# A change to a kernel

A Trainium2 kernel in raw Bass. Each change is traced through the code before it is run; then its result is given, and at the end why.

## The inputs

From the reference program:

~~~python
D_MODEL = 1024
BATCH = 1
SEQ = 1024
DEPTH = 2
DEC_BATCH = 8
DEC_SEQ = 4
PAST_LEN = 2048
PAGE_SIZE = 128
HEAD_DIM = 64
A_HEADS = 8
A_WIDTH = A_HEADS * HEAD_DIM
A_PATTERNS = ((128, 1), (512, 4), (2048, 16))
A_WIN_MAX = 2048
B_HEADS = 4
B_DK = 64
B_DV = 128
B_WIDTH = B_HEADS * B_DV
B_CHUNK = 128
ROPE_BASE = 10000.0
GN_EPS = 1e-5
C_HEADS = 16
C_KV_HEADS = 2
C_WIDTH = C_HEADS * HEAD_DIM
C_KV_WIDTH = C_KV_HEADS * HEAD_DIM
CMP_LEN = 32
CMP_STRIDE = 16
CMP_HIDDEN = 256
SEL_BLOCK = 64
SEL_TOPK = 16
SEL_FORCE = 1e9
C_WINDOW = 512
Q_BLOCK = 128
N_EVEN = (DEPTH + 1) // 2
N_ODD = DEPTH // 2
EVEN_SPLITS = (A_WIDTH, A_WIDTH, A_WIDTH, A_WIDTH, B_HEADS * B_DK, B_HEADS * B_DK, B_WIDTH, B_WIDTH)
D_IN_EVEN = 4 * A_WIDTH + 2 * B_HEADS * B_DK + 2 * B_WIDTH
D_MIX_EVEN = A_WIDTH + B_WIDTH
ODD_SPLITS = (C_WIDTH, C_KV_WIDTH, C_KV_WIDTH, C_KV_WIDTH, C_KV_WIDTH, C_KV_WIDTH, C_KV_WIDTH, 3 * C_HEADS, C_WIDTH)
D_MIX_ODD = C_WIDTH
RMS_EPS = 1e-6
~~~

The reference program's inputs, by name, type and shape:

~~~text
x_prompt: float32 [1, 1024, 1024]
x_sample: float32 [8, 4, 1024]
cache_a_k: float32 [1, 8, 2048, 8, 64]
cache_a_v: float32 [1, 8, 2048, 8, 64]
state_ret: float32 [1, 8, 4, 64, 128]
cache_c_kcmp: float32 [1, 160, 128, 2, 64]
cache_c_vcmp: float32 [1, 160, 128, 2, 64]
cache_c_ksel: float32 [1, 160, 128, 2, 64]
cache_c_vsel: float32 [1, 160, 128, 2, 64]
cache_c_kwin: float32 [1, 8, 512, 2, 64]
cache_c_vwin: float32 [1, 8, 512, 2, 64]
page_table: int32 [8, 16]
even_norm: float32 [1, 1024]
even_w_in: float32 [1, 1024, 3584]
even_w_out: float32 [1, 1024, 1024]
odd_norm: float32 [1, 1024]
odd_w_in: float32 [1, 1024, 2864]
odd_w_out: float32 [1, 1024, 1024]
cmp_pos_k: float32 [1, 32, 64]
cmp_w1_k: float32 [1, 2048, 256]
cmp_w2_k: float32 [1, 256, 64]
cmp_pos_v: float32 [1, 32, 64]
cmp_w1_v: float32 [1, 2048, 256]
cmp_w2_v: float32 [1, 256, 64]
final_norm: float32 [1024]
~~~

## The kernel

This version passes the check below. Parts that the changes do not touch are left out, as marked.

~~~python
import concourse.bass as bass
from concourse import mybir
import numpy as np
import math
# ... lines 5 to 10 stand in the diff
AX = mybir.AxisListType.X
P = 128
D = 1024
T = 1024
NT = T // P
NB, NJ = 8, 4
NS = NB * NJ
ROWS = T + NS
HD = 64
PAST = 2048
PAGE = 128
NPOOL = 160
SCALE = HD ** -0.5
BIG = 1e30
EPS_RMS, EPS_GN = 1e-6, 1e-5
# ... lines 26 to 31 stand in the diff
NPS = PAST // 16
NCS = NPS - 1
NSL = 33
CH = 256
STR = 96
AK = 4 * P + 4 * STR + NJ
def _constants():
    cols, parts = {}, []
    def put(name, a):
        a = np.asarray(a, np.float64).reshape(np.asarray(a).shape[0], -1)
        full = np.zeros((P, a.shape[1]), np.float32)
        full[:a.shape[0]] = a
        at = sum(x.shape[1] for x in parts)
        parts.append(full)
        cols[name] = (at, at + a.shape[1])
# ... lines 47 to 70 left out
    put("same", ((row // 32 == row.T // 32) & (row % NJ == row.T % NJ)).astype(float))
# ... lines 72 to 82 left out
    k3, q3 = np.arange(NS)[:, None, None], np.arange(NS)[None, None, :]
    put("intra_s", np.where((q3 >= k3) & (q3 // NJ == k3 // NJ), np.exp(lg[h3] * np.maximum(q3 - k3, 0)), 0.0) * SCALE)
    js = np.arange(NS)[:, None] % NJ
    put("qdec_s", np.exp(lg[h] * (js + 1.0)))
    put("kdec_s", np.exp(lg[h] * (NJ - 1.0 - js)) * SCALE)
    m3, t3 = np.arange(NB // 2)[None, :, None], np.arange(NS)[None, None, :]
    put("qmask_s", (t3 // NJ == 2 * m3 + p[:, :, None] // HD).astype(float))
    put("kmask_s", (np.arange(NS)[:, None] // NJ == np.arange(NB)[None, :]).astype(float))
    freqs = (10000.0 ** (-np.arange(32) / 32.0)).astype(np.float32)
    tok = np.concatenate([np.arange(T), np.zeros(P)]).reshape(NT + 1, P)
    tok[NT, :NS] = PAST + np.arange(NS) % NJ
    ang = (tok.astype(np.float32)[:, :, None] * freqs[None, None, :]).astype(np.float64)
    trig = np.stack([np.cos(ang), np.sin(ang)], axis=2).astype(np.float32)
    return np.concatenate(parts, axis=1), cols, trig, lg
CONST, COLS, TRIG, LOG_G = _constants()
def gemm_tiles():
    return [(t, P if t < NT else NS) for t in range(NT + 1)]
def next_round(nc, sems):
    nums = sorted(s.num for s in sems)
    first = nums[0]
    for at, num in enumerate(nums):
        if at + 1 == len(nums) or nums[at + 1] != num + 1:
            nc.sync.sem_clear(range(first, num + 1))
            first = nums[at + 1] if at + 1 < len(nums) else None
    nc.all_engine_barrier()
class Phase(ExitStack):
    def __init__(self, nc):
        super().__init__()
        self.nc, self.semaphores = nc, []
    def semaphore(self, name):
        s = self.enter_context(self.nc.semaphore(name))
        self.semaphores.append(s)
        return s
    def __exit__(self, *error):
        if error[0] is None:
# ... lines 118 to 132 stand in the diff
        z = sb("z", [P, 2, D])
        y = sb("y", [P, 2, D])
        g = sb("g", [P, D])
        stat = sb("stat", [P, 2, 4])
        tps = [ctx.enter_context(nc.psum_tensor(f"{dst[0].tensor.name}_tps{b}", [P, KD, P], F32)) for b in range(2)]
        acc = [ctx.enter_context(nc.psum_tensor(f"{dst[0].tensor.name}_acc{b}", [P, 512], F32)) for b in range(3)]
        gain_in = sem("gain_in")
        loaded = [sem(f"loaded{b}") for b in range(2)]
        squares = [sem(f"squares{b}") for b in range(2)]
        means = [sem(f"means{b}") for b in range(2)]
        roots = [sem(f"roots{b}") for b in range(2)]
        inverses = [sem(f"inverses{b}") for b in range(2)]
# ... lines 145 to 151 stand in the diff
        product = [sem(f"product{b}") for b in range(3)]
        evacuated = [sem(f"evacuated{b}") for b in range(3)]
        stored = [sem(f"stored{b}") for b in range(3)]
        n_loads = 1 if kind == "norm" else 1 + len(gates)
        def all_tiles(e, step):
            with e.Fori(0, NT // 2) as i:
# ... lines 158 to 163 stand in the diff
                for b in range(3):
                    sp.sem_inc(stored[b], 16)
                if kind == "norm":
                    sp.dma_start(g[:, :], gain.partition_broadcast(P)).then_inc(gain_in, 16)
                def load(u, b, rows, n):
                    sp.wait_ge(rows_ready[b], u + 1)
                    sp.dma_start(x[0:n, b, :], rows(src)).then_inc(loaded[b], 16)
                    if kind == "gate":
                        at = 0
                        for c0, c1 in gates[1:]:
                            sp.dma_start(z[0:n, b, at:at + c1 - c0], rows(gates[0])[:, c0:c1]).then_inc(loaded[b], 16)
                            at += c1 - c0
                all_tiles(sp, load)
                def store(i, t, n):
                    k = i * 3 + t // 3
# ... lines 179 to 191 stand in the diff
                    store(n_chunks - 1, t, n)
                for b in range(3):
                    sp.wait_ge(stored[b], 16 * (3 * n_chunks + 1))
            @block.scalar
            def _(act):
                def stats(u, b, rows, n):
                    if kind == "gate":
                        act.wait_ge(loaded[b], (u + 1) * (16 * (len(gates))))
                        nc.scalar.activation(z[0:n, b, :], z[0:n, b, :], ACT.Silu).then_inc(squares[b], 1)
                    else:
                        act.wait_ge(loaded[b], (u + 1) * 16)
                        nc.scalar.activation(z[0:n, b, :], x[0:n, b, :], ACT.Square,
                                             accum_out=stat[0:n, b, 0:1]).then_inc(squares[b], 1)
                        act.wait_ge(means[b], u + 1)
# ... lines 206 to 227 stand in the diff
                    dve.wait_ge(gain_in, 16)
                def rows_of(u, b, rows, n):
                    if kind == "gate":
                        dve.wait_ge(squares[b], u + 1)
                        dve.wait_ge(loaded[b], (u + 1) * (16 * (len(gates))))
                        dve.wait_ge(turned[b], u + 1)
                        nc.vector.tensor_tensor(y[0:n, b, :], x[0:n, b, :], z[0:n, b, :], ALU.mult).then_inc(rows_ready[b], 1)
                        return
                    dve.wait_ge(squares[b], u + 1)
                    nc.vector.tensor_scalar(stat[0:n, b, 1:2], stat[0:n, b, 0:1], 1.0 / D, EPS_RMS, ALU.mult, ALU.add).then_inc(means[b], 1)
                    dve.wait_ge(roots[b], u + 1)
                    nc.vector.reciprocal(stat[0:n, b, 3:4], stat[0:n, b, 2:3]).then_inc(inverses[b], 1)
                    dve.wait_ge(inverses[b], u + 1)
                    dve.wait_ge(turned[b], u + 1)
                    nc.vector.scalar_tensor_tensor(out=y[0:n, b, :], in0=x[0:n, b, :], scalar=stat[0:n, b, 3:4],
                                                   in1=g[0:n, :], op0=ALU.mult, op1=ALU.mult).then_inc(rows_ready[b], 1)
                for b in range(2):
# ... lines 245 to 263 stand in the diff
                    pe.sem_inc(turned[b], 1)
                def turn(u, b, rows, n):
                    pe.wait_ge(rows_ready[b], u + 2)
                    pe.wait_ge(yT_written[b], u + 1)
                    for k in range(KD):
                        last = nc.tensor.transpose(tps[b][:, k, 0:n], y[0:n, b, k * P:(k + 1) * P], ident[0:n, 0:n])
                    last.then_inc(turned[b], 1)
# ... lines 271 to 287 stand in the diff
        x = ctx.enter_context(nc.sbuf_tensor("fn_x", [P, NT + 1, D], F32))
        sq = ctx.enter_context(nc.sbuf_tensor("fn_sq", [P, D], F32))
        g = ctx.enter_context(nc.sbuf_tensor("fn_g", [P, D], F32))
        stat = ctx.enter_context(nc.sbuf_tensor("fn_stat", [P, 4, NT + 1], F32))
        loaded = [ctx.semaphore(f"fn_loaded{t}") for t in range(NT + 1)]
        gain_in = ctx.semaphore("fn_gain_in")
        squares = ctx.semaphore("fn_squares")
        means = ctx.semaphore("fn_means")
        roots = ctx.semaphore("fn_roots")
        inverses = ctx.semaphore("fn_inverses")
        normed = ctx.semaphore("fn_normed")
        stored = ctx.semaphore("fn_stored")
        cleared = ctx.semaphore("fn_cleared")
        with nc.Block() as block:
            @block.sync
            def _(sp):
                sp.dma_start(g[:, :], gain.partition_broadcast(P)).then_inc(gain_in, 16)
                for t, n in gemm_tiles():
                    fr = src[0][t * P:t * P + n, :] if t < NT else src[1]
                    sp.dma_start(x[0:n, t, :], fr).then_inc(loaded[t], 16)
                for t, n in gemm_tiles():
                    sp.wait_ge(normed, t + 1)
                    to = dst[0][t * P:t * P + n, :] if t < NT else dst[1]
                    sp.dma_start(to, x[0:n, t, :]).then_inc(stored, 16)
                sp.wait_ge(stored, 16 * (NT + 1))
            @block.scalar
            def _(act):
                act.wait_ge(cleared, 1)
                for t, n in gemm_tiles():
# ... lines 317 to 323 left out
            def _(dve):
                nc.vector.memset(stat[:, 0, :], 1.0).then_inc(cleared, 1)
                dve.wait_ge(squares, NT + 1)
                nc.vector.tensor_scalar(stat[:, 1, :], stat[:, 0, :], 1.0 / D, EPS_RMS, ALU.mult, ALU.add).then_inc(means, 1)
# ... lines 328 to 331 left out
                for t, n in gemm_tiles():
                    nc.vector.scalar_tensor_tensor(out=x[0:n, t, :], in0=x[0:n, t, :], scalar=stat[0:n, 3, t:t + 1],
                                                   in1=g[0:n, :], op0=ALU.mult, op1=ALU.mult).then_inc(normed, 1)
def attend_prompt(nc, con, kind, h, mix, n_pairs, kcmp=None, vcmp=None):
    sparse = kind == "sparse"
    NBR = 3 if sparse else 1
    n_rounds = n_pairs // 2
    with Phase(nc) as ctx:
        def sb(name, shape, dt=F32):
            return ctx.enter_context(nc.sbuf_tensor(f"{kind}_{name}", shape, dt))
        def sem(name):
            s = ctx.semaphore(f"{kind}_{name}")
            sems.append(s)
            return s
# ... lines 346 to 348 left out
        q_ac = [sb(f"q_ac{b}", [P, 2, 2, T], BF16) for b in range(2)]
        k_abc = [sb(f"k_abc{b}", [P, 2, 3, T], BF16) for b in range(1 if sparse else 2)]
        rest = [sb(f"rest{b}", [P, 512]) for b in range(2)]
        v_sb = [sb(f"v{b}", [P, 2, NT, HD]) if sparse else sb(f"v{b}", [P, NT, P]) for b in range(1 if sparse else 2)]
        pr = [sb(f"pr{b}", [P, T]) for b in range(2)]
# ... lines 354 to 359 left out
        if sparse:
            k_all = sb("k_all", [P, 2, 2, 3, T], BF16)
# ... lines 362 to 371 left out
        ps_s = [ctx.enter_context(nc.psum_tensor(f"{kind}_ps_s{b}", [P, T], F32)) for b in range(2)]
        ps_t = [ctx.enter_context(nc.psum_tensor(f"{kind}_ps_t{b}", [P, 4 * P], F32)) for b in range(2)]
        ps_o = [ctx.enter_context(nc.psum_tensor(f"{kind}_ps_o{b}", [P, 512], F32)) for b in range(2)]
        loaded = [sem("loaded_first"), sem("loaded_second")]
        k_loaded = [sem("k_loaded_sel"), sem("k_loaded_win")]
        copied_act, copied_dve, copied_pool = sem("copied_act"), sem("copied_dve"), sem("copied_pool")
        cut_first, cut_rest, cut_second, cut_done = sem("cut_first"), sem("cut_rest"), sem("cut_second"), sem("cut_done")
        gate_exp, gate_ready = sem("gate_exp"), sem("gate_ready")
        scores_ready, max_ready, probs_ready = sem("scores_ready"), sem("max_ready"), sem("probs_ready")
        turned = sem("turned")
        bank_free = [sem("bank_free0"), sem("bank_free1")]
        group_used, out_ready, stored, dve_step = sem("group_used"), sem("out_ready"), sem("stored"), sem("dve_step")
        kc_step, vc_loaded = sem("kc_step"), sem("vc_loaded")
        hp = h[0].rearrange("(t p) c -> p t c", p=P)
        def load_pair(sp, i, b, s):
            q0 = QC if sparse else QA
            todo = []
            for e in range(2):
                for dup in range(2):
                    todo.append((q_in[:, :, e, dup, :], hp[:, :, bass.ds(i * P + (q0 + e * HD), HD)]))
                    if not sparse:
                        todo.append((k_in[:, :, e, dup, :], hp[:, :, bass.ds(i * P + (KA + e * HD), HD)]))
            if sparse:
                todo.append((gl_in[:, :, :], hp[:, :, bass.ds(i * 6 + GL, 6)]))
            else:
                todo.append((v_sb[b][:, :, :], hp[:, :, bass.ds(i * P + VA, P)]))
# ... lines 398 to 412 left out
        width = [2 * 64 if blocks is None else P * len(blocks) for *_, blocks in jobs]
        groups = []
        of_job = []
        for n, w in enumerate(width):
# ... lines 417 to 420 left out
        last_group = {(j[0] * NT + j[1]): of_job[n][-1] for n, j in enumerate(jobs)}
        last_of_pair = [max(g for t, g in last_group.items() if t < NT), len(groups) - 1]
        by_act, busy_act, busy_dve = [], 0.0, 0.0
        for n, w in enumerate(width):
            busy_act += (2 if jobs[n][4] is None else 1) * 250 + w * 1.04
# ... lines 426 to 440 left out
        for n in range(len(jobs)):
            if n + 1 < len(jobs):
                steps.append(("exp", n + 1))
            for g in of_job[n]:
                steps += [("turn", g), ("take", g)]
                if pending is not None:
# ... lines 447 to 463 left out
        def parts_of(unit, b):
            what, e, x = unit
            cols = slice(x * 512, x * 512 + 512)
            if what == "q":
                return q_ac[b][:, e, 0, cols], None, q_ac[b][:, e, 1, cols]
            k = k_abc[b] if not sparse else k_all[:, b]
            return k[:, e, 0, cols], k[:, e, 1, cols], k[:, e, 2, cols]
# ... lines 471 to 473 left out
        def cut_dve(dve, unit, b, src, c, free):
# ... lines 475 to 477 left out
            nc.vector.scalar_tensor_tensor(out=rest[c % 2][:, :], in0=src, scalar=-SCALE if unit[0] == "q" else 1.0,
                                           in1=parts_of(unit, b)[0], op0=ALU.mult, op1=ALU.subtract).then_inc(free, 1)
        def cut_pool(pool, unit, b, c, free, n_free):
            pool.wait_ge(free, n_free)
            first, second, third = parts_of(unit, b)
            lo, hi = slice(0, HD), slice(HD, P)
            if unit[0] == "q":
# ... lines 485 to 488 left out
                nc.gpsimd.tensor_tensor(third[hi], rest[c % 2][hi, :], first[hi], ALU.subtract).then_inc(cut_done, 1)
            else:
# ... lines 491 to 494 left out
                nc.gpsimd.tensor_tensor(third[lo], rest[c % 2][lo, :], second[lo], ALU.subtract).then_inc(cut_done, 1)
            pool.wait_ge(cut_done, c + 1)
        def cut_pe(pe, unit, to, src=None):
            what, e, x = unit
            src = (q_in if what == "q" else k_in) if src is None else src
# ... lines 500 to 506 left out
        with nc.Block() as block:
            @block.sync
            def _(sp):
                n = load_pair(sp, 0, 0, loaded[0])
                if sparse:
# ... lines 512 to 515 left out
                    for m, (kcol, vcol) in enumerate(((KS, VS), (KW, VW))):
# ... lines 517 to 527 left out
            def _(pe):
                pe.wait_ge(loaded[0], 16 * N_LOADS)
                for c, (unit, b) in enumerate(first_cuts):
# ... lines 531 to 539 left out
            def _(act):
                if sparse:
# ... lines 542 to 544 left out
                    nc.scalar.copy(kc_all[:, :, 0, :], kc_in[:, :, :]).then_inc(kc_step, 1)
                for c, (unit, b) in enumerate(first_cuts):
                    cut_act(act, unit, b, ps_t[c % 2][:, :], c + 1, c)
            @block.vector
            def _(dve):
                if sparse:
                    dve.wait_ge(gate_exp, 1)
                    nc.vector.tensor_scalar(gate_den[0][:, :, :], gate_e[:, :, :], 1.0, None, ALU.add).then_inc(gate_ready, 1)
                    dve.wait_ge(gate_ready, 1)
                    dve.wait_ge(kc_step, 1)
                    nc.vector.tensor_tensor(kc_rest[:, :, :], kc_in[:, :, :], kc_all[:, :, 0, :], ALU.subtract).then_inc(kc_step, 1)
# ... lines 556 to 559 left out
                    nc.vector.tensor_tensor(kc_all[0:HD, :, 2, :], kc_rest[0:HD, :, :], kc_all[0:HD, :, 1, :], ALU.subtract).then_inc(kc_step, 1)
                    dve.wait_ge(kc_step, 4)
                for c, (unit, b) in enumerate(first_cuts):
                    cut_dve(dve, unit, b, ps_t[c % 2][:, :], c, bank_free[c % 2])
            @block.gpsimd
            def _(pool):
                for c, (unit, b) in enumerate(first_cuts):
# ... lines 567 to 569 left out
        with nc.Fori(0, n_rounds) as i:
            with nc.Block() as block:
                group_of_round = i // 2 if sparse else 0
                @block.sync
                def _(sp):
                    load_pair(sp, i * 2 + 1, 1, loaded[0])
                    for tt in range(2 * NT):
# ... lines 577 to 584 left out
                        sp.dma_start(mix[t * P:(t + 1) * P, bass.ds((i * 2 + b) * P, P)],
                                     o_sb[b][:, t, :, :].rearrange("p e d -> p (e d)")).then_inc(stored, 16)
                    sp.wait_ge(loaded[0], 16 * N_LOADS)
                    sp.wait_ge(loaded[1], 16 * N_LOADS)
                    sp.wait_ge(stored, 16 * 2 * NT)
# ... lines 590 to 593 left out
                def _(pool):
                    if sparse:
                        nc.gpsimd.tensor_copy(kc[:, :, :], kc_all[:, bass.ds(group_of_round, 1), :, :].rearrange("p g x c -> p (g x) c"))
                        nc.gpsimd.tensor_copy(vc[:, :], vc_all[:, bass.ds(group_of_round, 1), :].rearrange("p g d -> p (g d)")).then_inc(copied_pool, 1)
# ... lines 598 to 603 left out
                def take(eng, copy, g):
# ... lines 605 to 609 left out
                    rows = NCB if jobs[n][4] is None else P
                    w = 2 * P if jobs[n][4] is None else w
                    copy(prT[g % 3][0:rows, 0:w], ps_t[nb][0:rows, 0:w]).then_inc(bank_free[nb], 1)
                @block.scalar
                def _(act):
                    if sparse:
                        nc.scalar.copy(v_sb[0][:, 0, :, :], v_all[:, 0, :, bass.ds(group_of_round, 1), :].rearrange("p t g d -> p t (g d)"))
                        nc.scalar.copy(v_sb[0][:, 1, :, :], v_all[:, 1, :, bass.ds(group_of_round, 1), :].rearrange("p t g d -> p t (g d)")).then_inc(copied_act, 1)
                    for what, x in steps:
                        if what == "exp":
# ... lines 620 to 627 left out
                            if blocks is None:
# ... lines 629 to 638 left out
                        elif what == "take" and by_act[x]:
                            take(act, nc.scalar.copy, x)
# ... lines 641 to 649 left out
                def _(dve):
# ... lines 651 to 656 left out
                    def maximum(n):
# ... lines 658 to 662 left out
                        if blocks is None:
# ... lines 664 to 667 left out
                        else:
                            if n >= 2:
                                dve.wait_ge(turned, place["turn", of_job[n - 2][-1]] + 1)
                            nc.vector.tensor_tensor_reduce(
                                out=pr[n % 2][:, 0:width[n]], in0=s[:, 0:width[n]],
                                in1=con("abias")[:, (NT - 1 - t) * P:], scale=1.0, scalar=3e38, op0=ALU.add, op1=ALU.min,
                                accum_out=nmax[:, n % 2, 0:1]).then_inc(max_ready, 1)
                    def finish(tt):
# ... lines 676 to 679 left out
                        if sparse:
# ... lines 681 to 686 left out
                            nc.vector.tensor_reduce(o_sb[b][:, t, :, :], part[:, :, :].rearrange("p (e b) d -> p e d b", b=3),
                                                    AX, ALU.add).then_inc(out_ready, 1)
# ... lines 689 to 693 left out
                    if sparse:
                        nc.vector.tensor_copy(k_abc[0][:, :, :, :], k_all[:, bass.ds(group_of_round, 1), :, :, :].rearrange(
                            "p g m x t -> p (g m) x t")).then_inc(copied_dve, 1)
                    for what, x in steps:
# ... lines 698 to 703 left out
                        elif what == "cut":
# ... lines 705 to 708 left out
                            if sparse and x[1] == len(units) - 1:
                                dve.wait_ge(gate_exp, x[0] + 1)
                                nc.vector.tensor_scalar(gate_den[1 - x[0]][:, :, :], gate_e[:, :, :], 1.0, None, ALU.add).then_inc(gate_ready, 1)
                                dve.wait_ge(gate_ready, x[0] + 1)
                @block.tensor
                def _(pe):
# ... lines 715 to 723 left out
                    def scores(n):
# ... lines 725 to 731 left out
                        if blocks is None:
# ... lines 733 to 739 left out
                        for c0 in range(0, width[n], 512):
# ... lines 741 to 749 left out
                            for x, (m0, mask) in enumerate(masks):
                                last = nc.tensor.matmul(s[:, m0:m0 + P], con.ident16, mask, start=False, stop=x == len(masks) - 1)
                        last.then_inc(scores_ready, 1)
                    def turn(g):
# ... lines 754 to 757 left out
                        if jobs[n][4] is None:
# ... lines 759 to 769 left out
                    def times_v(g):
# ... lines 771 to 777 left out
                        if blocks is None:
# ... lines 779 to 801 left out
def retain(nc, con, h, mix, trig, state_out, state_in=None):
    sample = state_in is not None
    name = "ret_s" if sample else "ret"
    R = NS if sample else P
    n_rounds = 1 if sample else NT
    with Phase(nc) as ctx:
        def sb(nm, shape, dt=F32):
            return ctx.enter_context(nc.sbuf_tensor(f"{name}_{nm}", shape, dt))
        def sem(nm):
            s = ctx.semaphore(f"{name}_{nm}")
            sems.append(s)
            return s
# ... lines 814 to 821 left out
        kdm = sb("kdm", [NS, BH, NB, HD]) if sample else None
        n_t = 8 if sample else 6
        xT = sb("xT", [P, n_t, R])
        qdm = sb("qdm", [P, BH, NB // 2, NS]) if sample else None
# ... lines 826 to 834 left out
        ps_o = ctx.enter_context(nc.psum_tensor(f"{name}_ps_o", [P, o_banks, 512], F32))
# ... lines 836 to 839 left out
        zeroed = ctx.semaphore(f"{name}_zeroed")
        loaded, rotated, decayed, turned, xT_ready, masked, a_raw, a_ready = (
            sem(n) for n in "loaded rotated decayed turned xT_ready masked a_raw a_ready".split())
        update_ready, o_acc, state_new, var_ready, root_ready, out_ready, stored, dve_step = (
            sem(n) for n in "update_ready o_acc state_new var_ready root_ready out_ready stored dve_step".split())
        def load(sp, i, s):
            if sample:
                sp.dma_start(x[:, :], h[1][:, QB:QB + D]).then_inc(s, 16)
                sp.dma_start(cs[:, :, :], trig[NT, 0:NS]).then_inc(s, 16)
# ... lines 849 to 853 left out
            sp.dma_start(x[:, :], h[0][bass.ds(i * P, P), QB:QB + D]).then_inc(s, 16)
            sp.dma_start(cs[:, :, :].rearrange("p a f -> p (a f)"),
                         trig[bass.ds(i, 1)].rearrange("t p a f -> p (t a f)")).then_inc(s, 16)
# ... lines 857 to 867 left out
        def round_(i):
            with nc.Block() as block:
                @block.sync
                def _(sp):
# ... lines 872 to 876 left out
                    to = mix[T:ROWS, 512:D] if sample else mix[bass.ds(i * P, P), 512:D]
                    sp.dma_start(to, o[:, :, :].rearrange("p h e -> p (h e)")).then_inc(stored, 16)
                    if not sample:
                        sp.wait_ge(loaded, 32)
                    sp.wait_ge(stored, 16)
                @block.vector
                def _(dve):
# ... lines 884 to 895 left out
                    link(nc.vector.tensor_tensor(qk[:, :, 0, :], m1[:, :, :], m2[:, :, :], ALU.subtract))
                    nc.vector.tensor_tensor(m1[:, :, :], x1, sin, ALU.mult)
                    link(nc.vector.tensor_tensor(m2[:, :, :], x2, cos, ALU.mult))
                    nc.vector.tensor_tensor(qk[:, :, 1, :], m1[:, :, :], m2[:, :, :], ALU.add).then_inc(rotated, 1)
# ... lines 900 to 907 left out
                    if sample:
                        dve.wait_ge(decayed, 1)
                        for hh in range(BH):
                            last = nc.vector.tensor_tensor(kdm[:, hh, :, :], kd[:, hh, :].unsqueeze(1).broadcast_to([NS, NB, HD]),
                                                           con("kmask_s").unsqueeze(2).broadcast_to([NS, NB, HD]), ALU.mult)
# ... lines 913 to 915 left out
                    if sample:
                        dve.wait_ge(xT_ready, 1)
                        for hh in range(BH):
                            last = nc.vector.tensor_tensor(qdm[:, hh, :, :], xT[:, 4 + hh, :].unsqueeze(1).broadcast_to([P, NB // 2, NS]),
                                                           con("qmask_s").rearrange("p (m t) -> p m t", t=NS), ALU.mult)
# ... lines 921 to 927 left out
                    for hh in range(BH):
                        if sample:
                            u = ps_u[:, hh, :].rearrange("p (m v) -> p m v", v=BDV)
                            last = nc.vector.scalar_tensor_tensor(out=st[:, :, hh, :], in0=st[:, :, hh, :],
                                                                  scalar=float(np.exp(LOG_G[hh] * NJ)), in1=u,
                                                                  op0=ALU.mult, op1=ALU.add)
                        else:
                            half, m = slice(hh % 2 * HD, hh % 2 * HD + HD), hh // 2
                            last = nc.vector.scalar_tensor_tensor(out=st[half, m, :], in0=st[half, m, :],
                                                                  scalar=float(np.exp(LOG_G[hh] * P)),
                                                                  in1=ps_u[half, 0, m * BDV:(m + 1) * BDV],
                                                                  op0=ALU.mult, op1=ALU.add)
# ... lines 940 to 947 left out
                    link(nc.vector.tensor_reduce(mean0, po, AX, ALU.add))
                    link(nc.vector.tensor_scalar(mean[:, 0, :], mean[:, 0, :], 1.0 / BDV, None, ALU.mult))
                    link(nc.vector.tensor_tensor(o4, po, mean_b, ALU.subtract))
                    link(nc.vector.tensor_tensor(sq[:, :, :], o[:, :, :], o[:, :, :], ALU.mult))
                    link(nc.vector.tensor_reduce(mean[:, 1, :], sq[:, :, :], AX, ALU.add))
                    nc.vector.tensor_scalar(mean[:, 1, :], mean[:, 1, :], 1.0 / BDV, EPS_GN, ALU.mult, ALU.add).then_inc(var_ready, 1)
# ... lines 954 to 962 left out
                def _(pe):
# ... lines 964 to 973 left out
                    for hh in range(BH):
                        half, m = slice(hh % 2 * HD, hh % 2 * HD + HD), hh // 2
# ... lines 976 to 982 left out
                    for hh in range(BH):
                        half, m = slice(hh % 2 * HD, hh % 2 * HD + HD), hh // 2
                        acc = ps_o[0:R, 0, hh * BDV:(hh + 1) * BDV] if sample else ps_o[:, hh % 2, m * BDV:(m + 1) * BDV]
                        nc.tensor.matmul(acc, a[:, hh, :], v[:, hh, :], start=True, stop=False)
                        if sample:
                            for q in range(NB // 2):
                                last = nc.tensor.matmul(acc, qdm[:, hh, q, :], st[:, q, hh, :], start=False, stop=q == NB // 2 - 1)
                        else:
                            last = nc.tensor.matmul(acc, xT[half, 4 + m, :], st[half, m, :], start=False, stop=True)
                    last.then_inc(o_acc, 1)
                    for hh in range(BH):
                        half, m = slice(hh % 2 * HD, hh % 2 * HD + HD), hh // 2
# ... lines 995 to 1025 left out
def attend_samples_dilated(nc, con, h_s, cache_k, cache_v, mix):
    with Phase(nc) as ctx:
        def sb(nm, shape, dt=F32):
            return ctx.enter_context(nc.sbuf_tensor(f"ds_{nm}", shape, dt))
        def sem(nm):
            s = ctx.semaphore(f"ds_{nm}")
            sems.append(s)
            return s
# ... lines 1034 to 1049 left out
        ps_o = ctx.enter_context(nc.psum_tensor("ds_ps_o", [32, 512], F32))
        first_k, first_v, q_loaded, q_zero, q_turned, q_placed = (
            ctx.semaphore(f"ds_{n}") for n in "first_k first_v q_loaded q_zero q_turned q_placed".split())
        k_in, v_in, q_ready, turned, copied_act, copied_dve, scores_ready, max_ready, probs_ready = (
            sem(n) for n in "k_in v_in q_ready turned copied_act copied_dve scores_ready max_ready probs_ready".split())
        probs_turned, probsT_ready, o_ready, inverse, part_ready, out_ready, stored = (
            sem(n) for n in "probs_turned probsT_ready o_ready inverse part_ready out_ready stored".split())
        copied = [copied_act, copied_dve]
        def load(sp, n, cache, w, st, new, col, s):
# ... lines 1059 to 1063 left out
            sp.dma_start(new[:, :], h_s[bass.ds(n * NJ, NJ), col:col + 512]).then_inc(s, 16)
# ... lines 1065 to 1091 left out
        with nc.Fori(0, NB) as n:
            with nc.Block() as block:
                @block.sync
                def _(sp):
# ... lines 1096 to 1100 left out
                    for hh in range(8):
                        sp.dma_start(mix[bass.ds(T + n * NJ, NJ), hh * HD:(hh + 1) * HD],
                                     o[hh * NJ:(hh + 1) * NJ, :]).then_inc(stored, 16)
                    sp.wait_ge(k_in, 48)
                    sp.wait_ge(v_in, 48)
                    sp.wait_ge(stored, 16 * 8)
# ... lines 1107 to 1148 left out
                def _(dve):
                    nc.vector.tensor_copy(q_cur[:, :], q_all[:, bass.ds(n, 1), :].rearrange("p n c -> p (n c)")).then_inc(q_ready, 1)
# ... lines 1151 to 1153 left out
                    nc.vector.tensor_tensor_reduce(out=pr[:, :], in0=ps_s[:, 0:AK], in1=con("asbias"), scale=1.0, scalar=3e38,
                                                   op0=ALU.add, op1=ALU.min, accum_out=stat[:, 0:1]).then_inc(max_ready, 1)
# ... lines 1156 to 1165 left out
                    nc.vector.tensor_reduce(o[:, :], part[:, :, :].rearrange("p h d -> p d h"), AX, ALU.add).then_inc(out_ready, 1)
            next_round(nc, sems)
class Compressor:
# ... lines 1169 to 1174 left out
    def setup(self, w1, w2, pos):
        nc = self.nc
        with Phase(nc) as ctx:
            pe_in = ctx.enter_context(nc.sbuf_tensor("cmp_pos", [P, 2, 16], F32))
            ps = ctx.enter_context(nc.psum_tensor("cmp_ps", [P, 4], F32))
            loaded, zeroed, product, done = (ctx.semaphore(f"cmp_{n}") for n in "loaded zeroed product done".split())
            with nc.Block() as block:
# ... lines 1182 to 1194 left out
                def _(pe):
# ... lines 1196 to 1201 left out
                    last.then_inc(product, 1)
                @block.vector
                def _(dve):
                    nc.vector.memset(self.w2k[:, :, :, :], 0.0).then_inc(zeroed, 1)
                    dve.wait_ge(product, 1)
# ... lines 1207 to 1230 left out
def compress_prompt(nc, con, comp, h, kcmp, vcmp):
    with Phase(nc) as ctx:
        def sem(nm):
            return ctx.semaphore(f"cp_{nm}")
# ... lines 1235 to 1242 left out
        loaded, turned, copied, hidden, active, products, ready, stored = (
            sem(n) for n in "loaded turned copied hidden active products ready stored".split())
        with nc.Block() as block:
            @block.sync
            def _(sp):
                for m, col in enumerate((KC, VC)):
                    for g in range(2):
                        sp.dma_start(x[m][:, g, :, :], h[0][:, col + g * HD:col + (g + 1) * HD].rearrange("(p s) c -> p s c", s=16)).then_inc(loaded, 16)
                sp.wait_ge(ready, 2)
                sp.dma_start(kcmp, kc[:, :]).then_inc(stored, 16)
                sp.dma_start(vcmp, vc[:, :]).then_inc(stored, 16)
                sp.wait_ge(stored, 32)
# ... lines 1255 to 1288 left out
def attend_samples_sparse(nc, con, comp, h_s, pools, wins, page_table, branches, gathers):
    with Phase(nc) as ctx:
        def sb(nm, shape, dt=F32):
            return ctx.enter_context(nc.sbuf_tensor(f"ss_{nm}", shape, dt))
        def sem(nm):
            s = ctx.semaphore(f"ss_{nm}")
            sems.append(s)
            return s
# ... lines 1297 to 1302 left out
        rows = sb("rows", [P, NB + 1], I32)
# ... lines 1304 to 1329 left out
        win_in, stored = ctx.semaphore("ss_win_in"), ctx.semaphore("ss_stored")
        s = {n: sem(n) for n in
# ... lines 1332 to 1340 left out
        def load_windows(sp, n, which):
            for to, fr in ((kw_in, wins[0]), (vw_in, wins[1])):
                sp.dma_start(to[:, :, :].rearrange("p s c -> p (s c)"),
                             fr[bass.ds(n, 1)].rearrange("n (p s) c -> p (n s c)", s=4)).then_inc(which, 16)
            sp.dma_start(new_in[:, :, :].rearrange("j m c -> j (m c)"), h_s[bass.ds(n * NJ, NJ), KS:KS + 512]).then_inc(which, 16)
        with nc.Block() as block:
            @block.sync
            def _(sp):
# ... lines 1349 to 1357 left out
                sp.sem_inc(stored, 48)
# ... lines 1359 to 1370 left out
            def _(dve):
# ... lines 1372 to 1381 left out
                nc.vector.tensor_copy(row_cur[:, :], rows[:, 0:1]).then_inc(pre["index_ready"], 1)
# ... lines 1383 to 1396 left out
        with nc.Fori(0, NB) as n:
            with nc.Block() as block:
                @block.sync
                def _(sp):
                    sp.wait_ge(win_in, (n + 1) * 48)
                    sp.wait_ge(stored, (n + 1) * 48)
                    sp.sem_inc(s["windows_in"], 1)
                    for b, ready in enumerate(("cmp_o_ready", "sel_o_ready", "win_o_ready")):
# ... lines 1405 to 1407 left out
                        sp.dma_start(branches[b, bass.ds(n * 64, 64), :], o[:, b, :]).then_inc(stored, 16)
                @block.gpsimd
                def _(pool):
                    for which in ("ks", "kc", "vc", "vs"):
                        pool.wait_ge(gathers[which], (n + 1) * 16)
                        pool.sem_inc(s["rows_in"], 1)
                    nc.gpsimd.tensor_copy(row_cur[:, :], rows[:, bass.ds(n + 1, 1)]).then_inc(s["row_ready"], 1)
# ... lines 1415 to 1424 left out
                def copy_pieces_k(eng, copy, g):
                    eng.wait_ge(s["rows_in"], 2)
                    copy(kc_p[:, g, :, :], kc_in[:, :, g * HD:(g + 1) * HD]).then_inc(s["pieces_k"], 1)
                def copy_group(eng, copy, g):
# ... lines 1429 to 1431 left out
                    if g < G_CK:
                        copy(ksT[:, g * 512:(g + 1) * 512], src[:, :]).then_inc(done, 1)
                    elif g < G_WIN or G_CV <= g < G_PC:
# ... lines 1435 to 1439 left out
                        copy(xT[:, q // 2, (q % 2) * 4:(q % 2) * 4 + 4, :], v4(src[:, :])).then_inc(done, 1)
                    elif g == G_WIN:
                        copy(kwT[:, :], src[:, :]).then_inc(done, 1)
                    elif g == G_NEW:
                        copy(newT[:, :, :], src[:, 0:2 * NJ].rearrange("p (m j) -> p m j", j=NJ)).then_inc(done, 1)
                    elif g == G_PC:
                        copy(pcT[:, :], src[0:NCS, 0:64]).then_inc(done, 1)
                    elif g < G_PW:
                        x = g - G_PS
                        copy(pselT[:, 8 * x:8 * x + 8, :], src[:, :].rearrange("p (c k) -> p c k", c=8)).then_inc(done, 1)
                    else:
                        copy(pwinT[:, :, :], src[:, 0:256].rearrange("p (c k) -> p c k", c=4))
                        copy(pselnT[:, :], src[0:NJ, 256:320])
                        copy(pwinnT[:, :], src[0:NJ, 320:384]).then_inc(done, 1)
# ... lines 1454 to 1567 left out
                def _(dve):
# ... lines 1569 to 1586 left out
                    nc.vector.tensor_copy(q_cur[:, :], q_all[:, bass.ds(n, 1), :].rearrange("p n c -> p (n c)")).then_inc(s["q_ready"], 1)
# ... lines 1588 to 1644 left out
        with nc.Block() as block:
            @block.sync
            def _(sp):
                sp.wait_ge(stored, (NB + 1) * 48)
# ... lines 1649 to 1653 left out
def mix_sample_branches(nc, h_s, branches, mix_s):
    with Phase(nc) as ctx:
# ... lines 1656 to 1658 left out
        loaded, gates, step, ready, stored = (ctx.semaphore(f"mb_{n}") for n in "loaded gates step ready stored".split())
        n_loads = 1 + 3 * NB
# ... lines 1661 to 1665 left out
        with nc.Block() as block:
            @block.sync
            def _(sp):
# ... lines 1669 to 1671 left out
                sp.dma_start(mix_s, out[:, :]).then_inc(stored, 16)
                sp.wait_ge(stored, 16)
            @block.scalar
            def _(act):
                load(act, range(1, NB, 2))
                act.wait_ge(loaded, 16 * n_loads)
                nc.scalar.activation(gl[:, :], gl[:, :], ACT.Sigmoid).then_inc(gates, 1)
            @block.vector
            def _(dve):
                dve.wait_ge(loaded, 16 * n_loads)
                dve.wait_ge(gates, 1)
# ... lines 1683 to 1688 left out
                nc.vector.tensor_tensor(out[:, :], b[:, 0, :], b[:, 1, :], ALU.add).then_inc(step, 1)
                dve.wait_ge(step, 2)
                nc.vector.tensor_tensor(out[:, :], out[:, :], b[:, 2, :], ALU.add).then_inc(ready, 1)
def store_rows(nc, name, pairs):
    with Phase(nc) as ctx:
        stored = ctx.semaphore(f"{name}_stored")
        with nc.Block() as block:
            @block.sync
            def _(sp):
                for to, fr in pairs:
                    sp.dma_start(to, fr).then_inc(stored, 16)
                sp.wait_ge(stored, 16 * len(pairs))
class Constants:
    def __init__(self, nc, ctx, dram):
# ... lines 1703 to 1706 left out
        self.rows = {n: P for n in COLS}
        self.rows.update(asbias=32, adiag=32, newmask=64, winmask=64, same=64, overlap=NCS, intra_s=NS, qdec_s=NS,
                         kdec_s=NS, kmask_s=NS)
        with Phase(nc) as phase, nc.Block() as block:
            loaded, cast = phase.semaphore("constants_in"), phase.semaphore("constants_cast")
# ... lines 1712 to 1724 left out
def build(nc, i, o):
    h0 = nc.dram_tensor("h0", [ROWS, E_COLS], F32, kind="Internal").ap()
# ... lines 1727 to 1736 left out
    with ExitStack() as ctx:
# ... lines 1738 to 1748 left out
        project(nc, ident, "gate", both(mix0), i["even_w_out"], D, both(x1),
                gates=(both(h0), (ZA, ZA + 512), (ZB, ZB + 512)), residual=x0)
        project(nc, ident, "norm", both(x1), i["odd_w_in"], O_COLS, both(h1), gain=i["odd_norm"])
        pairs = []
        for name, col in (("kc", KC), ("vc", VC), ("ks", KS), ("vs", VS), ("kw", KW), ("vw", VW)):
# ... lines 1754 to 1779 left out
def kernel(**inputs):
# ... lines 1781 to 1792 left out
    for name, shape in _OUT:
        cols = 512 if name[:2] == "a_" else P
# ... lines 1795 to 1799 left out
~~~

## The check

Each version is built for the chip and then run in the instruction-level simulator with its race detector on. The run must end, and the outputs must be finite and agree with the reference within bounds. A version can fail by a data race, a semaphore race, a deadlock, NaN or inf, wrong values, a read of memory that it has not written, or a refusal by the build. The simulator fills memory that was never written with NaN and refuses most reads of bytes that still belong to an earlier tile.

## Change 1, to the kernel above

~~~diff
--- before.py
+++ after.py
@@ -5,6 +5,7 @@
 from contextlib import ExitStack
 F32 = mybir.dt.float32
 BF16 = mybir.dt.bfloat16
+F32R = mybir.dt.float32r
 I32 = mybir.dt.int32
 ALU = mybir.AluOpType
 ACT = mybir.ActivationFunctionType
@@ -26,6 +27,7 @@
 QA, KA, VA, ZA, QB, KB, VB, ZB, E_COLS = 0, 512, 1024, 1536, 2048, 2304, 2560, 3072, 3584
 QC, KC, VC, KS, VS, KW, VW, GL, ZC, O_COLS = 0, 1024, 1152, 1280, 1408, 1536, 1664, 1792, 1840, 2864
 KD = D // P
+CUT_AFTER = 5
 BH, BDV = 4, 128
 NPC = T // 16
 NCB = NPC - 1
@@ -118,15 +120,16 @@
             next_round(self.nc, self.semaphores)
         return super().__exit__(*error)
 def project(nc, ident, kind, src, w, n_cols, dst, gain=None, gates=None, residual=None):
-    chunk = next(c for c in range(512, 0, -2) if n_cols % c == 0)
+    chunk = next(c for c in range(448, 0, -2) if n_cols % c == 0)
     n_chunks = n_cols // chunk
     with Phase(nc) as ctx:
         def sb(name, shape, dt=F32):
             return ctx.enter_context(nc.sbuf_tensor(f"{dst[0].tensor.name}_{name}", shape, dt))
         def sem(name):
             return ctx.semaphore(f"{dst[0].tensor.name}_{name}")
-        yT = sb("yT", [P, KD, (NT + 1) * P])
-        wbuf = sb("w", [P, KD, 2, chunk])
+        y_lo, y_hi = (sb(n, [P, KD, (NT + 1) * P], F32R) for n in ("y_lo", "y_hi"))
+        w_raw = sb("w_raw", [P, KD, chunk])
+        w_lo, w_hi = (sb(n, [P, KD, 2, chunk], F32R) for n in ("w_lo", "w_hi"))
         res = sb("res", [P, 3, chunk])
         outb = sb("out", [P, 3, chunk])
         x = sb("x", [P, 2, D])
@@ -145,7 +148,8 @@
         rows_ready = [sem(f"rows_ready{b}") for b in range(2)]
         turned = [sem(f"turned{b}") for b in range(2)]
         yT_written = [sem(f"yT_written{b}") for b in range(2)]
-        w_in = sem("w_in")
+        y_high = [sem(f"y_high{b}") for b in range(2)]
+        w_in, w_high, w_cut = sem("w_in"), sem("w_high"), sem("w_cut")
         w_used = sem("w_used")
         pad_zero = sem("pad_zero")
         res_in = [sem(f"res_in{b}") for b in range(3)]
@@ -158,6 +162,10 @@
                 for b in range(2):
                     step(i, b, lambda a: a[0][bass.ds((i * 2 + b) * P, P), :], P)
             step(NT // 2, 0, lambda a: a[1], NS)
+        def buffer_of(w_, i):
+            return w_[:, :, bass.ds(i % 2, 1), :].rearrange("p k a c -> p k (a c)")
+        def load_w(e, i):
+            e.dma_start(w_raw[:, :, :], w[:, bass.ds(i * chunk, chunk)].rearrange("(k p) c -> p k c", p=P)).then_inc(w_in, 16)
         with nc.Block() as block:
             @block.sync
             def _(sp):
@@ -179,13 +187,9 @@
                     sp.wait_ge(evacuated[t % 3], k + 2)
                     to = dst[0][t * P:t * P + n, :] if t < NT else dst[1]
                     sp.dma_start(to[:, bass.ds(i * chunk, chunk)], outb[0:n, t % 3, :]).then_inc(stored[t % 3], 16)
-                def load_w(i):
-                    sp.dma_start(wbuf[:, :, bass.ds(i % 2, 1), :].rearrange("p k a c -> p k (a c)"),
-                                 w[:, bass.ds(i * chunk, chunk)].rearrange("(k p) c -> p k c", p=P)).then_inc(w_in, 16)
-                load_w(0)
                 with sp.Fori(0, n_chunks - 1) as i:
-                    sp.wait_ge(w_used, i + 1)
-                    load_w(i + 1)
+                    sp.wait_ge(w_cut, i + 1)
+                    load_w(sp, i + 1)
                     for t, n in gemm_tiles():
                         store(i, t, n)
                 for t, n in gemm_tiles():
@@ -206,22 +210,37 @@
                         nc.scalar.activation(stat[0:n, b, 2:3], stat[0:n, b, 1:2], ACT.Sqrt).then_inc(roots[b], 1)
                 def evacuate(i, b, n, col):
                     act.wait_ge(turned[b], i + 2)
-                    nc.scalar.copy(yT[:, :, col], tps[b][:, :, 0:n]).then_inc(yT_written[b], 1)
+                    nc.scalar.copy(y_hi[:, :, col], tps[b][:, :, 0:n]).then_inc(y_high[b], 1)
+                def w_high_part(i):
+                    act.wait_ge(w_in, (i + 1) * 16)
+                    act.wait_ge(w_used, i + 1)
+                    nc.scalar.copy(buffer_of(w_hi, i), w_raw[:, :, :]).then_inc(w_high, 1)
+                def load_residual(i, t, n):
+                    act.wait_ge(evacuated[t % 3], i * 3 + t // 3 + 1)
+                    fr = residual[0][t * P:t * P + n, :] if t < NT else residual[1]
+                    act.dma_start(res[0:n, t % 3, :], fr[:, bass.ds(i * chunk, chunk)]).then_inc(res_in[t % 3], 16)
+                act.wait_ge(loaded[0], 16)
+                load_w(act, 0)
                 for b in range(2):
                     act.sem_inc(yT_written[b], 1)
+                act.sem_inc(w_used, 1)
                 with act.Fori(0, NT // 2) as i:
                     for b in range(2):
                         stats(i, b, None, P)
                     for b in range(2):
                         evacuate(i, b, P, bass.ds((i * 2 + b) * P, P))
                 stats(NT // 2, 0, None, NS)
+                w_high_part(0)
                 evacuate(NT // 2, 0, NS, slice(T, T + NS))
+                with act.Fori(0, n_chunks - 1) as i:
+                    for t, n in gemm_tiles():
+                        if residual is not None:
+                            load_residual(i, t, n)
+                        if t == CUT_AFTER:
+                            w_high_part(i + 1)
                 if residual is not None:
-                    with act.Fori(0, n_chunks) as i:
-                        for t, n in gemm_tiles():
-                            act.wait_ge(evacuated[t % 3], i * 3 + t // 3 + 1)
-                            fr = residual[0][t * P:t * P + n, :] if t < NT else residual[1]
-                            act.dma_start(res[0:n, t % 3, :], fr[:, bass.ds(i * chunk, chunk)]).then_inc(res_in[t % 3], 16)
+                    for t, n in gemm_tiles():
+                        load_residual(n_chunks - 1, t, n)
             @block.vector
             def _(dve):
                 if kind == "norm":
@@ -245,19 +264,44 @@
                     dve.sem_inc(rows_ready[b], 1)
                 for b in range(3):
                     dve.sem_inc(evacuated[b], 1)
-                nc.vector.memset(yT[:, :, ROWS:], 0.0).then_inc(pad_zero, 1)
-                all_tiles(dve, rows_of)
-                with dve.Fori(0, n_chunks) as i:
+                nc.vector.memset(y[:, 0, 0:KD * (P - NS)], 0.0).then_inc(pad_zero, 1)
+                dve.wait_ge(pad_zero, 1)
+                zeros = y[:, 0, 0:KD * (P - NS)].rearrange("p (k c) -> p k c", k=KD)
+                nc.vector.tensor_copy(y_hi[:, :, ROWS:], zeros)
+                nc.vector.tensor_copy(y_lo[:, :, ROWS:], zeros).then_inc(pad_zero, 1)
+                def y_low_part(i, b, n, col):
+                    dve.wait_ge(y_high[b], i + 1)
+                    nc.vector.tensor_tensor(y_lo[:, :, col], tps[b][:, :, 0:n], y_hi[:, :, col].bitcast(F32),
+                                            ALU.subtract).then_inc(yT_written[b], 1)
+                def w_low_part(i):
+                    dve.wait_ge(w_high, i + 1)
+                    nc.vector.tensor_tensor(buffer_of(w_lo, i), w_raw[:, :, :], buffer_of(w_hi, i).bitcast(F32),
+                                            ALU.subtract).then_inc(w_cut, 1)
+                def take_product(i, t, n):
+                    k = i * 3 + t // 3
+                    dve.wait_ge(product[t % 3], k + 1)
+                    dve.wait_ge(stored[t % 3], (k + 1) * 16)
+                    if residual is None:
+                        nc.vector.tensor_copy(outb[0:n, t % 3, :], acc[t % 3][0:n, 0:chunk]).then_inc(evacuated[t % 3], 1)
+                    else:
+                        dve.wait_ge(res_in[t % 3], (k + 1) * 16)
+                        nc.vector.tensor_tensor(outb[0:n, t % 3, :], acc[t % 3][0:n, 0:chunk], res[0:n, t % 3, :],
+                                                ALU.add).then_inc(evacuated[t % 3], 1)
+                with dve.Fori(0, NT // 2) as i:
+                    for b in range(2):
+                        rows_of(i, b, None, P)
+                    for b in range(2):
+                        y_low_part(i, b, P, bass.ds((i * 2 + b) * P, P))
+                rows_of(NT // 2, 0, None, NS)
+                w_low_part(0)
+                y_low_part(NT // 2, 0, NS, slice(T, T + NS))
+                with dve.Fori(0, n_chunks - 1) as i:
                     for t, n in gemm_tiles():
-                        k = i * 3 + t // 3
-                        dve.wait_ge(product[t % 3], k + 1)
-                        dve.wait_ge(stored[t % 3], (k + 1) * 16)
-                        if residual is None:
-                            nc.vector.tensor_copy(outb[0:n, t % 3, :], acc[t % 3][0:n, 0:chunk]).then_inc(evacuated[t % 3], 1)
-                        else:
-                            dve.wait_ge(res_in[t % 3], (k + 1) * 16)
-                            nc.vector.tensor_tensor(outb[0:n, t % 3, :], acc[t % 3][0:n, 0:chunk], res[0:n, t % 3, :],
-                                                    ALU.add).then_inc(evacuated[t % 3], 1)
+                        take_product(i, t, n)
+                        if t == CUT_AFTER:
+                            w_low_part(i + 1)
+                for t, n in gemm_tiles():
+                    take_product(n_chunks - 1, t, n)
             @block.tensor
             def _(pe):
                 for b in range(2):
@@ -271,17 +315,18 @@
                 all_tiles(pe, turn)
                 pe.wait_ge(yT_written[0], NT // 2 + 2)
                 pe.wait_ge(yT_written[1], NT // 2 + 1)
-                pe.wait_ge(pad_zero, 1)
+                pe.wait_ge(pad_zero, 2)
                 with pe.Fori(0, n_chunks) as i:
-                    pe.wait_ge(w_in, (i + 1) * 16)
+                    pe.wait_ge(w_cut, i + 1)
                     for t, n in gemm_tiles():
                         pe.wait_ge(evacuated[t % 3], i * 3 + t // 3 + 1)
                         for k in range(KD):
-                            last = nc.tensor.matmul(acc[t % 3][:, 0:chunk], yT[:, k, t * P:(t + 1) * P],
-                                                    wbuf[:, k, bass.ds(i % 2, 1), :].rearrange("p a c -> p (a c)"),
-                                                    start=(k == 0), stop=(k == KD - 1))
-                            if t == 1 and k == 0:
-                                last.then_inc(w_used, 1)
+                            for x, (rows, cols) in enumerate(((y_lo, w_hi), (y_hi, w_lo), (y_hi, w_hi))):
+                                last = nc.tensor.matmul(acc[t % 3][:, 0:chunk], rows[:, k, t * P:(t + 1) * P],
+                                                        cols[:, k, bass.ds(i % 2, 1), :].rearrange("p a c -> p (a c)"),
+                                                        start=(k == 0 and x == 0), stop=(k == KD - 1 and x == 2))
+                                if t == 1 and k == 0 and x == 0:
+                                    last.then_inc(w_used, 1)
                         last.then_inc(product[t % 3], 1)
 def final_norm(nc, src, gain, dst):
     with Phase(nc) as ctx:
~~~

### Trace

1. The diff, hunk by hunk.
 - It adds `F32R` and `CUT_AFTER = 5`.
 - In `project`, the chunk limit falls from 512 to 448. `yT` becomes `y_lo`, `y_hi`. `wbuf` becomes `w_raw` (one slot) and `w_lo`, `w_hi` (two slots).
 - Semaphores `y_high[2]`, `w_high`, `w_cut` are added.
 - Helpers `buffer_of` and `load_w(e, i)` are added.
 - SP loses the first weight load, and later loads wait on `w_cut`.
 - ACT gains `act.wait_ge(loaded[0], 16)`, the first weight load, the high parts, and residual loads interleaved with them.
 - DVE gains a zero staging in `y`, the low parts and `take_product`.
 - PE waits on `w_cut` and `pad_zero` 2, and runs three matmuls per k.

2. Chunk sizes. 3584 gives 448 (8 chunks). 1024 gives 256 (4 chunks). 2864 = 16·179 gives 358 (8 chunks). All are even, and 448 fp32 is 1792 B, within one 2 KiB bank. PSUM use is two `tps` of two banks plus three `acc`, seven banks of eight.

3. SBUF space at chunk 448, bytes per partition.
 - `y_lo`, `y_hi`: 73728. `w_raw`: 14336. `w_lo`, `w_hi`: 57344.
 - `res`, `outb`: 10752. `x`, `z`, `y`: 24576. `g`: 4096. `stat`: 32.
 - The sum is 184864 against about 212992 usable. The resident constants' total is in left-out lines, so no overflow can be asserted.

4. Are the operands legal? `y_hi` and `w_hi` are written by ACT copies into F32R tiles, and `y_lo` and `w_lo` by DVE subtracts into F32R tiles. The pad is written by `tensor_copy` into both. So every matmul operand has an F32R-typed writer, and both operands share the dtype. The DVE subtract has one PSUM input (`tps`) and one SBUF input, which the Trainium skill's PSUM page allows.

5. Values. lo·hi + hi·lo + hi·hi drops only lo·lo. `start` falls at k=0, x=0 and `stop` at k=7, x=2, so there is one accumulation group per bank. No value fault appears.

6. Pad. The memset covers `y[:, 0, 0:768]`, with 8·96 = 768 ≤ 1024. DVE waits `pad_zero` 1 before the two copies read it. `ROWS:` spans 1056 to 1152, 96 columns. PE waits 2, which only the second copy reaches. Could `rows_of(0, 0)` overwrite `y` while the copies still read? In the norm kind, DVE waits on `inverses`, incremented by a later DVE instruction than the copies. In the gate kind no wait covers the copies; the order there is DVE's own, and the vector page says the next op does not start until the pipe empties. A later write therefore follows the reads. This is a small residual risk.

7. `yT_written`. ACT gives 1, then DVE gives one per `y_low_part`. PE's `turn(u=0)` waits 1; DVE's first increment depends through `y_high` and `turned` on that very turn, so it cannot satisfy the wait early. Final values are 1+5 = 6 for b=0 and 1+4 = 5 for b=1, matching `NT // 2 + 2` and `NT // 2 + 1`. `tps[b]` is rewritten only after DVE's read, since DVE now increments. ACT and DVE take the same `tps[b]` in turn through `y_high`.

8. Weight slots. `w_high_part(0)` needs `w_in` 16 and `w_used` 1 (from ACT). `w_high_part(1)` needs `w_used` 2, from round 0's t=1 matmul, and writes slot 1. `w_high_part(2)` needs 3, from round 1's t=1, so round 0's reads of slot 0 are over. `w_low_part` follows through `w_high`. `w_raw` is reloaded after `w_cut` i+1, that is after both ACT and DVE have read it. `w_in` has one DMA in flight at a time: the ACT load ends before `w_cut` 1, which releases the SP load.

9. Is there a cycle? Round i: DVE after t=5 waits `w_high` i+2. ACT reaches it after `load_residual(i, 5)`, which needs `evacuated[2]` 3i+2, the evacuation of t=2. The load was issued at the start of SP's round i on `w_cut` i+1. PE at t=8 needs the evacuation of t=5, already done. In the prelude ACT does `stats(4)` before `w_high_part(0)`, and DVE does `rows_of(4)` before `w_low_part(0)`. On SP, ACT and DVE the last chunk runs outside the loops with index n_chunks−1. Nothing closes into a cycle.

10. The new `act.wait_ge(loaded[0], 16)`. Which increments reach 16? In the norm kind, `load(0, 0)` issues one DMA on `loaded[0]`. The next needs `rows_ready[0]` 2, which needs DVE after ACT's `squares`, which follows the wait. So there the 16 belongs to one DMA.

11. In the gate call for `x1`, `gates` has three entries. `load` issues `x[0:n, b, :]` and then, per `for c0, c1 in gates[1:]`, two DMAs into `z`, each `.then_inc(loaded[b], 16)`. That is 48 on `loaded[0]` in round 0, with nothing between the three. The old waits, `(u + 1) * (16 * (len(gates)))`, take the full 48. The new wait takes 16, which any of the three, or a mixture of their per-engine increments, can meet. The DMA page says completion is not FIFO per issuing engine, and that when DMAs in flight share one semaphore an intermediate count does not tell which landed. SP's issue order therefore does not select the first DMA.

12. Does the ambiguity damage data? The wait only delays `load_w(act, 0)`, and `stats` waits 48 before reading `z`. No bytes depend on it. As a semaphore condition, however, it is a wait that different unordered increments can meet, and the gate call `project(nc, ident, "gate", ...)` is in `build`. Remaining waits on `res_in`, `stored` and `evacuated` keep their former counts.

13. Weighing. Slots, counts, operands and loop order close. The fault that stands is `act.wait_ge(loaded[0], 16)` in the gate kind, present on every schedule because the three DMAs are always concurrent. The residual risks are the unseen SBUF total and the same-engine overwrite of `y`. The forecast is that the race detector reports a semaphore race on `loaded0` in the gate projection; a pass would need the detector to tolerate a partial count that guards no data.

Verdict before the run: it fails with a semaphore race (chance of passing: 35 in 100).

### Result

The version failed with a semaphore race.

~~~text
SemaphoreRace: Activation (I-3530) waits for semaphore $229 x1_loaded0 >= 16, which can be met by SP (I-3388) (incremented it to 16) and also by SP (I-3400) (incremented it to 48): on hardware the wait may pass after either.
~~~

## Trying a fix

Step 11 found this: `act.wait_ge(loaded[0], 16)` is the `x1_loaded0 >= 16` wait, which I-3388 (to 16) and I-3400 (to 48) can both meet. In the `x1` call the gate kind must wait for all three loads, 48; the norm kind keeps 16.

~~~diff
--- before.py
+++ after.py
@@ -220,5 +220,5 @@
                     fr = residual[0][t * P:t * P + n, :] if t < NT else residual[1]
                     act.dma_start(res[0:n, t % 3, :], fr[:, bass.ds(i * chunk, chunk)]).then_inc(res_in[t % 3], 16)
-                act.wait_ge(loaded[0], 16)
+                act.wait_ge(loaded[0], 16 if kind == "norm" else 16 * len(gates))
                 load_w(act, 0)
                 for b in range(2):
~~~

In the `x1` call 48 needs every load of round 0, as `stats` already demands. The next load into `loaded[0]` waits for `rows_ready[0]` 2, which follows `squares` and so this wait; no later increment races, and no cycle forms. SBUF and counts elsewhere stay. What remains is a fault that the early stop hid, such as the F32R numerics or the reuse of `y` after the zero copies; both look less likely than a pass. Chance of passing: 84 in 100.

The patched version failed with a data race.

~~~text
RaceCondition: Single-core race (core 0)
WRITE(x1_y) without proper synchronization with prior op READ(x1_y) which is DVE instruction #709, but this WRITE is only synchronized with DVE instructions through #707.
Prior Instruction I-3688 : DVE TensorCopy out=[dt.float32r@x1_y_lo_set+1056:[[9216, 128], [1152, 8], [1, 96]]] in=[dt.float32@x1_y_set:[[2048, 128], [1, 768]]]  update:S[x1_pad_zero]++1
Current Instruction I-3701 : DVE TensorTensor wait:S[x1_turned0]>=R[DVE_tmp_3694] out=[dt.float32@x1_y_set:[[2048, 128], [1, 1024]]] in=[dt.float32@x1_x_set:[[2048, 128], [1, 1024]], dt.float32@x1_z_set:[[2048, 128], [1, 1024]]] op=AluOpType.mult  update:S[x1_rows_ready0]++1
~~~

### A second try, on top of the first

The first try cured its fault: `x1_loaded0` no longer appears, and a data race that it hid now shows. Change 1 stages zeros in `y[:, 0, 0:KD * (P - NS)]`. DVE instruction #709 (I-3688), the copy into `y_lo[:, :, ROWS:]`, reads those 768 elements and raises `pad_zero` to 2. In the gate kind, `rows_of(0, 0)` then waits on `squares`, `loaded` and `turned`, none of which follows that copy, and I-3701 writes 1024 elements of the same slot. DVE has waited only for `pad_zero` 1, the memset, hence "only synchronized with DVE instructions through #707". Step 6 noted this overlap as a small risk. The repair must give DVE a wait that the second copy meets; placed right after it, `pad_zero` 2 covers both copies and both kinds.

~~~diff
--- before.py
+++ after.py
@@ -270,4 +270,5 @@
                 nc.vector.tensor_copy(y_hi[:, :, ROWS:], zeros)
                 nc.vector.tensor_copy(y_lo[:, :, ROWS:], zeros).then_inc(pad_zero, 1)
+                dve.wait_ge(pad_zero, 2)
                 def y_low_part(i, b, n, col):
                     dve.wait_ge(y_high[b], i + 1)
~~~

Only the memset and the second copy raise `pad_zero`, one each, so 2 means that both copies have ended before any `rows_of` writes `y`. The wait depends on DVE's own earlier work, so it closes no cycle, and PE's wait for 2 is unchanged. Slot reuse of `w_raw`, `w_hi`, `w_lo` and `tps` is covered by existing counts. The risk is a later hidden race or an F32R value error, which weighs less than a pass. Chance of passing: 86 in 100.

The patched version passed the check.

The pass confirms that a wait for 48 and a DVE wait for `pad_zero` 2 suffice together; the patched version was not run on a chip. The patch cures both faults and keeps the change. In the norm kind the second wait adds little, as `inverses` already covers the copies. In the gate kind the first weight load gives up its overlap with unfinished `z` loads of round 0, slot 0. "must wait for all three loads" is too strong: a semaphore raised by one load alone would do. "The repair must give DVE a wait" is too strong as well: the zeros could be staged in `outb`, whose first write already waits for a product that PE makes after its own wait for `pad_zero` 2.

## Why change 1 failed

The rule for the first fault lies behind its message: where only DMAs raise a semaphore, an increment that a wait does not count must be ordered after the wait, or after the increments that the wait counts. Here a wait for 16 counts one load, and the other two are ordered after neither. The Trainium skill's DMA page agrees that completion is not FIFO per issuing engine. Before the change every wait on `loaded` took a round's full sum, and SP issued the first weight load after its row loads, with no wait of its own.

The second fault has its own rule: a write over bytes that an earlier compute instruction of the same engine reads needs an explicit drain or a wait that is met only after the read has completed, be it by that instruction's increment or by a later one's, as with `inverses` in the norm kind. Its message counts DVE as synchronized with itself only as far as its waits reach, not by program order. Before the change the pad was a memset straight into `yT`, so nothing read `y` before `rows_of` first wrote it, and only PE had to wait for `pad_zero`.

On a chip the early pass looks harmless by the code. The wait only delays a load into `w_raw`, and `stats` waits for 48 itself before touching `z`. Not run.

The trace in hindsight. The forecast was right about the first failure. Step 11 decided it, with the right cause, and step 12 rightly found that no bytes depend on the wait.

Step 6 found the overlap in `y` and that no wait covers it in the gate kind, but then closed it wrongly. It is false in "the next op does not start until the pipe empties" as an ordering claim: the same vector page adds "A next op that is not held starts earlier". Once the first fault was gone, the check reported just this overwrite as a data race. The patched version adds `dve.wait_ge(pad_zero, 2)` after the two copies and passes; the run before it, with the first repair alone, failed, so the pass needed order there.

Step 13 is false in "the three DMAs are always concurrent". Nothing orders their completions, but overlap on every run is not shown. It also ranked the overwrite of `y` as a residual risk, where it was a second fault.

The recounted chunk sizes, the 184864 bytes, the seven PSUM banks and the semaphore totals hold. Whether those bytes fit beside the resident constants rested on left-out lines. The patched version adds no buffer.

To carry over. When a change adds a wait on a DMA semaphore, count every DMA that increments it before the next ordered point, in each mode of the function. Where nothing orders their completions, only the full sum, or a semaphore that one DMA alone raises, identifies what was met, even if the wait merely delays other work. When a change borrows a buffer for staging, find the wait between its last read and the next write, also when one engine does both.
